# A change to a kernel

A Trainium2 kernel in Tile. Each change is traced through the code before it is run; then its result is given, and at the end why.

## The inputs

From the reference program:

~~~python
D_MODEL = 1024
BATCH = 1
SEQ = 1024
DEPTH = 2
N_MIXERS = 2
N_LRU = (DEPTH + 1) // 2
N_FOX = DEPTH // 2
D_RNN = D_MODEL
LRU_BLOCKS = 16
LRU_BLOCK_DIM = D_RNN // LRU_BLOCKS
CONV_WIDTH = 4
LRU_C = 8.0
N_HEADS = 16
HEAD_DIM = D_MODEL // N_HEADS
Q_BLOCK = 128
D_FF = 4 * D_MODEL
EPS = 1e-6
NEG_INF = -1e30
kernel_name = "hawk_fox_interleaved_trunk"
_drawn_inputs = setup_inputs
def setup_inputs(seed: int = 0) -> dict:
    key = jax.random.key(seed)
    ks = jax.random.split(key, 20)
    f32 = jnp.float32
    nrm = lambda k, shape, fan_in: jax.random.normal(k, shape, f32) * (fan_in ** -0.5)
    a0 = jax.random.uniform(ks[12], (N_LRU, D_RNN), f32, minval=0.9, maxval=0.999)
    return {
        "x": jax.random.normal(ks[0], (BATCH, SEQ, D_MODEL), f32),
        "mix_norm": 1.0 + 0.02 * jax.random.normal(ks[1], (DEPTH, D_MODEL), f32),
        "mlp_norm": 1.0 + 0.02 * jax.random.normal(ks[2], (DEPTH, D_MODEL), f32),
        "mlp_w1": nrm(ks[3], (DEPTH, D_MODEL, D_FF), D_MODEL),
        "mlp_w2": nrm(ks[4], (DEPTH, D_FF, D_MODEL), D_FF),
        "lru_w_in": nrm(ks[5], (N_LRU, D_MODEL, 2 * D_RNN), D_MODEL),
        "lru_conv_w": nrm(ks[6], (N_LRU, CONV_WIDTH, D_RNN), CONV_WIDTH),
        "lru_conv_b": 0.02 * jax.random.normal(ks[7], (N_LRU, D_RNN), f32),
        "lru_w_r": nrm(ks[8], (N_LRU, LRU_BLOCKS, LRU_BLOCK_DIM, LRU_BLOCK_DIM), LRU_BLOCK_DIM),
        "lru_b_r": 0.1 * jax.random.normal(ks[9], (N_LRU, LRU_BLOCKS, LRU_BLOCK_DIM), f32),
        "lru_w_i": nrm(ks[10], (N_LRU, LRU_BLOCKS, LRU_BLOCK_DIM, LRU_BLOCK_DIM), LRU_BLOCK_DIM),
        "lru_b_i": 0.1 * jax.random.normal(ks[11], (N_LRU, LRU_BLOCKS, LRU_BLOCK_DIM), f32),
        "lru_lambda": jnp.log(a0) - jnp.log1p(-a0),
        "lru_w_out": nrm(ks[13], (N_LRU, D_RNN, D_MODEL), D_RNN),
        "fox_w_in": nrm(ks[14], (N_FOX, D_MODEL, 3 * D_MODEL + N_HEADS), D_MODEL),
        "fox_b_f": jax.random.uniform(ks[15], (N_FOX, N_HEADS), f32, minval=1.0, maxval=6.0),
        "fox_q_gain": 1.0 + 0.02 * jax.random.normal(ks[16], (N_FOX, HEAD_DIM), f32),
        "fox_k_gain": 1.0 + 0.02 * jax.random.normal(ks[17], (N_FOX, HEAD_DIM), f32),
        "fox_w_out": nrm(ks[18], (N_FOX, D_MODEL, D_MODEL), D_MODEL),
    }
def setup_inputs(seed=0):
    import zlib
    import numpy as np
    out = dict(_drawn_inputs(seed))
    spreads = {}
    factors = {'mix_norm': 4.195,
     'lru_b_r': 5.683,
     'lru_b_i': 3.745,
     'fox_q_gain': 8.0,
     'fox_k_gain': 8.0,
     'mlp_norm': 3.873}
    for name, (base, spread) in spreads.items():
        noise = np.random.default_rng([zlib.crc32(name.encode()), seed]).standard_normal(out[name].shape)
        drawn = base * np.exp(spread * noise) if base else spread * noise
        out[name] = __import__('jax').numpy.asarray(drawn.astype(out[name].dtype))
    for name, factor in factors.items():
        out[name] = (out[name] * factor).astype(out[name].dtype)
    return out
~~~

## The kernel

This version passes the check below. Parts that the changes do not touch are left out, as marked.

~~~python
# ... lines 1 to 4 stand in the diff
from concourse.masks import make_identity
from concourse._compat import with_exitstack
F32 = mybir.dt.float32
F32R = mybir.dt.float32r
AF = mybir.ActivationFunctionType
ALU = mybir.AluOpType
PSUM = bass.MemoryType.PSUM
DRAM = bass.MemoryType.DRAM
P = 128
# ... lines 14 to 17 left out
def tile_trunk(
    ctx: ExitStack,
# ... lines 20 to 34 left out
    fox_w_in: bass.AP,
# ... lines 36 to 40 left out
):
    nc = tc.nc
    S = x.shape[1]
    D = x.shape[2]
    FF = mlp_w1.shape[2]
    NH = fox_b_f.shape[1]
    HD = D // NH
    HPT = P // HD
    KT = D // P
    TT = S // P
    H = S // 2
    HB = H // P
    NCH = FF // D
    HALVES = (slice(0, H), slice(H, S))
    const = ctx.enter_context(tc.tile_pool(name="const", bufs=1))
    dram = ctx.enter_context(tc.tile_pool(name="dram", bufs=1, space=DRAM))
    def scope(name, side=None):
        return tc.tile_pool(name=name, bufs=1, side=side, reuse_waits="tile")
    now = {}
    psum = ctx.enter_context(tc.tile_pool(name="psum", bufs=1, space=PSUM))
    BANKS = {"pj": (0, 1), "sc": (2, 3), "tp": (4, 5), "mn": (6,), "pv": (7,),
             "out": (0, 1, 2, 3, 6, 7, 4, 5)}
    taken = {}
    def bank(tag):
        if isinstance(tag, str):
# ... lines 66 to 75 stand in the diff
    ones_h = const.tile([P, P], F32R, name="ones_h")
    pcol = const.tile([P, 2 * P], F32, name="pcol")
    sp8 = const.tile([P, 2, KT], F32, name="sp8")
    eps = const.tile([P, 1], F32, name="eps")
    nc.gpsimd.memset(eps, EPS)
    rho = const.tile([P, S], F32, name="rho")
    unit = const.tile([P, 1], F32, name="unit")
    nc.gpsimd.memset(unit, 1.0)
# ... lines 84 to 109 stand in the diff
    def pair_tiles(pool, tag):
        return [
            (
                pool.tile([P, S], F32R, tag=f"{tag}h{k}", name=f"{tag}h{k}"),
                pool.tile([P, S], F32R, tag=f"{tag}l{k}", name=f"{tag}l{k}"),
            )
            for k in range(KT)
        ]
    def gain_split(dst, src, g, sl):
        xh, xl = dst
        nc.scalar.activation(xh[:, sl], src, AF.Identity, scale=g)
        nc.vector.scalar_tensor_tensor(
            xl[:, sl], src, g, xh[:, sl].bitcast(F32), ALU.mult, ALU.subtract
        )
    def sumsq_add(ssq, src, first, hf, tmp):
        acc = ssq[:, HALVES[hf]]
        if first:
            nc.scalar.activation(acc, src, AF.Square)
        else:
            sq = tmp("sq")
            nc.scalar.activation(sq, src, AF.Square)
            nc.gpsimd.tensor_tensor(acc, acc, sq, ALU.add)
    def rsqrt(dst, v, bias, tmp, table):
        t = tmp("rs")
        with tc.issue_after(table):
            nc.scalar.activation(t, v, AF.Ln, bias=bias)
            nc.scalar.activation(dst, t, AF.Exp, scale=-0.5)
        t = tmp("rs")
        nc.scalar.activation(t, dst, AF.Square)
        nc.vector.scalar_tensor_tensor(t, v, bias, t, ALU.add, ALU.mult)
        nc.vector.tensor_scalar(t, t, -0.5, 1.5, ALU.mult, ALU.add)
        nc.vector.tensor_tensor(dst, dst, t, ALU.mult)
    def ln_exp_table():
        return tc.keep_in_program_order(
            nc.scalar.preload_act_table_set("natural_log_exp_and_others")
        )
    def mean_bcast(sq, ones, tmp, tag="mn"):
# ... lines 147 to 159 stand in the diff
            tag = share.get(name, name)
            return pool.tile([P, H], dt, tag=tag, name=f"t_{name}", bufs=bufs.get(tag, 1))
        return tmp
# ... lines 163 to 170 stand in the diff
        tmp = temps(st, sq=2)
        xt = []
        def load_x(hf):
            for t in range(hf * HB, (hf + 1) * HB):
                xt.append(st.tile([P, D], F32, name=f"xt{t}"))
                nc.sync.dma_start(xt[t], x[0, t * P:(t + 1) * P, :])
        prows = []
        for i in range(2):
            prows.append(st.tile([P, P], F32, name=f"prow{i}"))
            nc.vector.memset(prows[i], 0.0)
        n_rows = [0, 0]
        def rows(i, name, *aps):
            cols[name] = i * P + n_rows[i]
            c0 = 0
            for ap in aps:
                n, w = ap.shape
                nc.scalar.dma_start(prows[i][n_rows[i]:n_rows[i] + n, c0:c0 + w], ap)
                c0 += w
            n_rows[i] += n
        def to_columns(i):
            ps = bank("mn")
# ... lines 192 to 199 left out
        first_w = [load_w(lru_w_in[0], 0, c0) for c0 in (D, 0)]
        load_x(1)
        rows(1, "mlp", mlp_norm.rearrange("l (k p) -> (l k) p", p=P))
# ... lines 203 to 210 left out
        nc.vector.memset(cst[:, 0, :], 1.0 / D)
        nc.vector.memset(cst[:, 1, :], 0.0)
        for j in range(HPT):
            hs_ = slice(j * HD, (j + 1) * HD)
            nc.vector.memset(cst[hs_, 1, hs_], 1.0 / HD)
        nc.vector.tensor_copy(ones_d, cst[:, 0, :])
        nc.vector.tensor_copy(ones_h, cst[:, 1, :])
        def lru_rates():
            lam = pcol[:, cols["lam"]:cols["lam"] + KT]
            s1 = st.tile([P, KT], F32, name="s1")
            s2 = st.tile([P, KT], F32, name="s2")
            s3 = st.tile([P, KT], F32, name="s3")
            s4 = st.tile([P, KT], F32, name="s4")
            nc.vector.scalar_tensor_tensor(s1, lam, -1.0, lam, ALU.mult, ALU.min)
            nc.scalar.activation(s1, s1, AF.Sigmoid)
            nc.vector.tensor_scalar(s2, s1, -1.0, 2.0, ALU.mult, ALU.add)
            nc.vector.reciprocal(s2, s2)
            nc.vector.tensor_tensor(s2, s2, s1, ALU.mult)
            nc.vector.tensor_tensor(s3, s2, s2, ALU.mult)
            n_terms = 10
            nc.vector.memset(s4, 2.0 / (2 * n_terms - 1))
            for j in range(n_terms - 2, -1, -1):
                nc.vector.tensor_tensor(s4, s4, s3, ALU.mult)
                nc.vector.tensor_scalar(s4, s4, 1.0, 2.0 / (2 * j + 1), ALU.mult, ALU.add)
            nc.vector.tensor_tensor(s4, s4, s2, ALU.mult)
            nc.vector.tensor_scalar(s1, lam, -1.0, 0.0, ALU.mult, ALU.max)
            nc.vector.tensor_tensor(s4, s4, s1, ALU.add)
            nc.vector.tensor_scalar(sp8[:, 0, :], s4, 8.0, None, ALU.mult)
            nc.vector.tensor_scalar(sp8[:, 1, :], s4, -8.0, None, ALU.mult)
        ssq = st.tile([P, S], F32, name="ssq")
        for hf in range(2):
            sl = HALVES[hf]
            xk = []
            for k in range(KT):
                ps = bank(("tp", "sc", "pv", "tp", "sc")[k % 5])
# ... lines 246 to 250 left out
                gain_split(acts[k], ps, col("mix", k), sl)
                xk.append(st.tile([P, H], F32, tag="xk", name="xk", bufs=2 * KT))
                nc.vector.tensor_copy(xk[k], ps)
                sumsq_add(ssq, xk[k], k == 0, hf, tmp)
                nc.sync.dma_start(x_sp[k][:, sl], xk[k])
            norm_rho(ssq, hf, tmp)
            if hf == 0:
                to_columns(1)
                lru_rates()
        for v, r0 in ((1.0, 0), (-1.0, 4)):
            rows_v = st.tile([NH, 2, S], F32, tag="pm", name="pm", bufs=2)
            nc.gpsimd.memset(rows_v, v)
# ... lines 263 to 283 stand in the diff
            nc.vector.tensor_tensor(t, a, b, ALU.subtract)
            return t
        yield "p1", x11
        yield "p2", x21
        t1 = made(x12, x11)
        yield "p5", t1
        t2 = made(x22, t1)
        yield "p6", t2
        yield "p7", made(x22, x12)
        yield "p3", x22
        yield "p4", made(x21, t2)
    def strassen(nd, load, right, evict, sp, n_s, behind=None):
# ... lines 296 to 310 stand in the diff
                return s2
            if p in ("p5", "p7"):
                return kept[u][0 if p == "p5" else 2]
            if p == "p3":
                a12 = raw(12, u)
                nc.vector.tensor_tensor(a12, a12, kept[u][1], ALU.subtract)
                return a12
            return raw({"p1": 11, "p2": 12, "p4": 22}[p], u)
        def new_banks(n):
            n_sets = 8 // nd
            s = (sets[0] + min(n, n_sets - 1)) % n_sets
            return [bank(s * nd + q) for q in range(nd)]
        banks = {}
        for p in PRODUCTS:
            if p in ("p1", "p2", "p5"):
                banks[p] = new_banks(("p1", "p2", "p5").index(p))
            else:
                banks[p] = banks["p5" if p == "p3" else "p1"]
            fresh = p in ("p1", "p2", "p5")
            for u in range(nu):
                src = left(p, u)
                w = weight_unit(src)
                for ii in range(ni):
                    i = u * ni + ii
                    x = right(p, i)
                    for q in range(nd):
                        c = (ii * nd + q) * P
                        wh, wl = w[:, 0, c:c + P], w[:, 1, c:c + P]
                        ps = banks[p][q]
                        go = dict(skip_group_check=not fresh)
                        nc.tensor.matmul(ps, wh, x[:, 0], start=fresh and i == 0, stop=False, **go)
                        nc.tensor.matmul(ps, wl, x[:, 0], start=False, stop=False, **go)
                        nc.tensor.matmul(ps, wh, x[:, 1], start=False, stop=i == NP - 1, **go)
# ... lines 344 to 347 left out
        sets[0] += min(3, 8 // nd - 1)
    def mixer_out(name, w2d, ys, g0, close):
        tu = ops_st.enter_context(scope(f"tu_{name}"))
        units = {
            p: [
                tu.tile([P, 2, H], F32R, name=f"u{p}{i}") if i < NP - 1 or p == "p1" else None
                for i in range(NP)
# ... lines 355 to 357 left out
        ssq = rho
        order = [i + a * NP for i in range(NP) for a in range(2)]
        ND = 3
        with scope(f"tp_{name}") as tp:
            tmp = temps(tp)
            xs, begun, last = {}, {}, None
            def prepare(i):
                for (a, hf), xd in xs.items():
                    nc.scalar.activation(
                        xd, xd, AF.Identity, scale=col("mlp", g0 + i + a * NP)
                    )
                new = lambda: tp.tile([P, H], F32, tag="t", name="t", bufs=3)
# ... lines 370 to 396 stand in the diff
                if n >= ND:
                    begin(d)
                a, i = divmod(d, NP)
                for hf in range(2):
# ... lines 401 to 407 stand in the diff
                    xs[a, hf] = xd
                if n % 2:
                    if i == NP - 1:
                        close()
                        last = ops_st.enter_context(scope(f"tv_{name}", "right"))
# ... lines 413 to 419 stand in the diff
            def norm():
                for hf in range(2):
                    norm_rho(rho, hf, lambda n, dt=F32: hp.tile(
                        [P, H], dt, tag="t", name=f"t_{n}", bufs=6), hf)
            for g in range(FF // (4 * P)):
                held, h = {}, {}
                def load(blk, u):
                    nh, kh = blk // 10 - 1, blk % 10 - 1
                    r, c = (kh * NP + 2 * u) * P, (4 * g + 2 * nh) * P
                    return w1[r:r + 2 * P, c:c + 2 * P].rearrange("(i p) n -> p i n", p=P)
                def store(p, q, t):
                    nc.sync.dma_start(hid[2 * g + q][PRODUCTS.index(p)], t)
                def hidden(key, q, c, hf):
                    t = hp.tile([P, H], F32, tag="h", name="h", bufs=8)
                    nc.vector.scalar_tensor_tensor(
                        t, c, 0.0, rho[:, HALVES[hf]], ALU.max, ALU.mult
# ... lines 436 to 438 left out
                def evict(p, q, ps):
                    if p in ("p1", "p6", "p5"):
                        held[p, q] = t = hp.tile([P, H], F32, tag="cp", name="cp", bufs=6)
                        nc.scalar.copy(t, ps)
# ... lines 443 to 445 left out
                    else:
                        t = held[{"p2": "p1", "p7": "p5", "p3": "p6"}[p], q]
                        nc.vector.tensor_tensor(t, ps, t, ALU.add)
                        hidden({"p2": 11, "p7": 22, "p3": 12}[p], q, t, p != "p2")
                    if p == "p4":
                        new = lambda: hp.tile([P, H], F32, tag="t", name="t", bufs=6)
                        for o, src in operand_sums(new, *(h[k, q] for k in (11, 12, 21, 22))):
                            store(o, q, src)
                strassen(2, load, lambda p, i: units[p][i], evict, sp, 2, None if g else norm)
        ops_st.close()
        between()
        with scope(f"t{layer}") as tp, scope(f"x{layer}") as xp, scope(f"q{layer}") as sp2:
            xs = [xp.tile([P, S], F32, name=f"x{d}") for d in range(KT)]
            sets[0] = 0
# ... lines 460 to 466 stand in the diff
                    j = NP * ch + u
                    r = (4 * (j // 2) + 2 * kh + j % 2) * P
                    return w2[r:r + P, nh * H:(nh + 1) * H].rearrange("(i p) n -> p i n", p=P)
# ... lines 470 to 476 stand in the diff
                    for n, hf, done in {
                        "p1": ((0, 0, False),), "p2": ((0, 0, True),), "p6": ((0, 1, False),),
                        "p5": ((1, 1, False),), "p7": ((1, 1, True),), "p3": ((0, 1, True),),
                        "p4": ((1, 0, True),),
                    }[p]:
                        d = q + n * NP
                        xd = xs[d][:, HALVES[hf]]
# ... lines 484 to 491 stand in the diff
        with scope("lru") as lp:
            def tmp(name, dt=F32):
                return lp.tile([P, S], dt, tag=name, name=f"l_{name}", bufs=1 + (name == "g"))
            graws = []
            for i in range(2):
                graws.append(lp.tile([P, 2, P], F32, name=f"graw{i}"))
                nc.gpsimd.memset(graws[i], 0.0)
            def gates(c, xc, xch, xcl, g, gh, gl):
                rg, ig = (tmp(bias) for bias in ("br", "bi"))
                for gi, (gt, bias) in enumerate(((rg, "br"), (ig, "bi"))):
                    for sl in HALVES:
                        ps = bank("tp")
# ... lines 504 to 510 left out
                a2 = tmp("a2")
                nc.scalar.activation(a2, rg, AF.Square)
                nc.vector.scalar_tensor_tensor(th, a2, 1.0, th, ALU.add, ALU.mult)
                nc.scalar.activation(th, th, AF.Sqrt)
                nc.gpsimd.tensor_tensor(ig, ig, xc, ALU.mult)
                nc.vector.tensor_tensor(ig, ig, th, ALU.mult)
                hs = tmp("hs")
                nc.vector.tensor_tensor_scan(hs, rg, ig, 0.0, ALU.mult, ALU.add)
                nc.vector.tensor_tensor(g, g, hs, ALU.mult)
                split_to(ys[c][0], ys[c][1], g)
            conv = None
            for c in range(KT):
                wx = load_w(lru_w_in[0], 0, D + c * P) if c else first_w[0]
                graw = graws[c % 2]
                for gi, gw in enumerate((lru_w_r, lru_w_i)):
                    for j in range(HPT):
                        js = slice(j * HD, (j + 1) * HD)
                        nc.sync.dma_start(graw[js, gi, js], gw[0, c * HPT + j])
                wg = load_w(lru_w_in[0], 0, c * P) if c else first_w[1]
                xp = lp.tile([P, 3 + S], F32, tag="xp", name="xp", bufs=1)
                nc.gpsimd.memset(xp[:, 0:3], 0.0)
                for hf in range(2):
                    ps = bank("pj")
                    project(ps, wx, acts, hf)
                    nc.vector.tensor_tensor(
                        xp[:, 3 + hf * H:3 + (hf + 1) * H], ps, rho[:, HALVES[hf]], ALU.mult
# ... lines 537 to 543 left out
                nc.vector.tensor_scalar(
                    xc, xp[:, 0:S], col("cw", c), col("cb", c), ALU.mult, ALU.add
                )
                for j in range(1, 4):
                    nc.vector.scalar_tensor_tensor(
                        xc, xp[:, j:j + S], col("cw", j * KT + c), xc, ALU.mult, ALU.add
# ... lines 550 to 552 left out
                g = tmp("g")
                for hf in range(2):
                    ps = bank("sc")
                    project(ps, wg, acts, hf)
                    nc.vector.tensor_tensor(g[:, HALVES[hf]], ps, rho[:, HALVES[hf]], ALU.mult)
                nc.scalar.activation(g, g, AF.Gelu_apprx_tanh)
# ... lines 559 to 566 stand in the diff
    def operands():
        now["a"] = a_st.enter_context(scope("a1", "right"))
        acts2.extend(pair_tiles(now["a"], "a"))
    def fin0(p, d, hf, xd, tmp):
        sl = HALVES[hf]
        gain_split(acts2[d], xd, col("mix", KT + d), sl)
# ... lines 573 to 583 stand in the diff
        mask = fp.tile([P, H], F32, name="mask")
        nc.gpsimd.memset(mask, 0.0)
        nc.gpsimd.affine_select(
            out=mask[:, H - P:], in_=mask[:, H - P:], compare_op=ALU.is_ge, fill=NEG,
            base=0, pattern=[[-1, P]], channel_multiplier=1,
        )
        gqk = fp.tile([P, 1], F32, name="gqk")
        nc.vector.tensor_copy(gqk, col("qkg"))
        nc.vector.tensor_scalar(gqk[:HD], gqk[:HD], HD ** -0.5, None, ALU.mult)
        table = ln_exp_table().ins
        def head_norm(ps, gain, hf):
            n = tmp("hn")
# ... lines 596 to 624 stand in the diff
                )
                nc.scalar.copy(k1[HD:, sl], n[HD:])
                nc.vector.tensor_tensor(
                    k1[:HD, sl], n[HD:], k1[HD:, sl].bitcast(F32), ALU.subtract
# ... lines 629 to 635 stand in the diff
            def half(hf):
                sl = HALVES[hf]
                ps = bank("pj")
                project(ps, w, acts2, hf)
                vn = tmp("sq")
                nc.vector.tensor_tensor(vn, ps, rho[:, sl], ALU.mult)
                pt = bank("mn")
                for b in range(HB):
                    nc.tensor.transpose(
                        pt[:, b * P:(b + 1) * P], vn[:, b * P:(b + 1) * P], ident
                    )
                src = pt.rearrange("p (b j d) -> p b j d", b=HB, j=HPT)
                for j in range(HPT):
                    vs = V[j][:, hf * HB:(hf + 1) * HB]
                    split_to(vs[:, :, 0, :], vs[:, :, 1, :], src[:, :, j, :])
            return V, half
        def softmax_rows(head, i):
            q1, q2, k1, k2 = head
            w = (i + 1) * P
            qs = slice(i * P, (i + 1) * P)
            E = fp.tile([P, S], F32, tag="E", name="E", bufs=4)
            mx = None
            cuts = [0, w] if w <= H else [0, min(H, w - 2 * P), w]
            for c0, c1 in zip(cuts, cuts[1:]):
                n = c1 - c0
                nn = max(n, 2 * P)
                ps = bank("sc")
                ks = slice(c0, c0 + nn)
                nc.tensor.matmul(ps[:, :nn], q1[:, qs], k1[:, ks], start=True, stop=False)
                nc.tensor.matmul(ps[:, :nn], q2[:, qs], k2[:, ks], start=False, stop=True)
                mc = fp.tile([P, 1], F32, tag="mx", name="mx", bufs=8)
                nc.vector.tensor_tensor_reduce(
                    E[:, c0:c1], ps[:, :n],
                    mask[:, H - n:] if c1 == w else zero.to_broadcast([P, n]),
                    -1.0, BIG if mx is None else mx, ALU.add, ALU.min, mc,
                )
                mx = mc
            den = fp.tile([P, 1], F32, tag="den", name="den", bufs=8)
            with tc.issue_after(table):
                nc.scalar.activation(
                    E[:, :w], E[:, :w], AF.Exp, bias=mx, scale=-1.0, accum_out=den
                )
            rden = fp.tile([P, 1], F32, tag="rden", name="rden", bufs=8)
            nc.vector.reciprocal(rden, den)
            nc.gpsimd.tensor_scalar(E[:, :w], E[:, :w], rden, 1.0, ALU.mult, ALU.mult)
            return E
        def transpose_rows(Es, b2, skip):
            pth = fp.tile([P, 2, 2, P], F32R, tag="pth", name="pth", bufs=PT_BUFS)
            ptl = fp.tile([P, 2, 2, P], F32R, tag="ptl", name="ptl", bufs=PT_BUFS)
            pt = bank("tp")
            for n, (bo, u) in enumerate(((1, 0), (1, 1), (0, 0), (0, 1))):
# ... lines 687 to 691 left out
            c0 = P if skip else 0
# ... lines 693 to 697 left out
            split_to(fh[:, c0:], fl[:, c0:], pt[:, c0:])
            return pth, ptl
        def weigh_values(po, V, pt, b2, first, last):
            for n, bo in enumerate((1, 0)):
                vb = V[:, 2 * b2 + bo].rearrange("p a d -> p (a d)")
                for m, src in enumerate(pt):
                    nc.tensor.matmul(
                        po[:, :2 * P], vb, src[:, n].rearrange("p u q -> p (u q)"),
                        start=first and n == 0 and m == 0, stop=last and n == 1 and m == 1,
                    )
        def put_out(h, g, po):
            lo = fp.tile([HD, 2 * P], F32, tag="lo", name="lo", bufs=2)
            nc.scalar.copy(lo, po[HD:, :2 * P])
            o = fp.tile([HD, 2 * P], F32, tag="o", name="o", bufs=2)
            nc.vector.tensor_tensor(o, po[:HD, :2 * P], lo, ALU.add)
            nc.sync.dma_start(
                o_sp[h // HPT, (h % HPT) * HD:(h % HPT + 1) * HD, g * 2 * P:(g + 1) * 2 * P], o
            )
        os_ = pair_tiles(now["a"], "a")
        def load_out(p):
            for sl in HALVES:
                o = tmp("hn")
                nc.sync.dma_start(o, o_sp[p][:, sl])
                split_to(os_[p][0][:, sl], os_[p][1][:, sl], o)
        heads, vals = {}, {}
        halves = {}
        def decay_rows(h):
# ... lines 725 to 758 stand in the diff
            nc.vector.scalar_tensor_tensor(lf, z, -1.0, z, ALU.mult, ALU.min)
            sig = nc.scalar.activation(lf, lf, AF.Sigmoid)
            with tc.issue_after(sig.ins):
                nc.scalar.activation(lf, lf, AF.Ln, scale=-1.0, bias=1.0)
            t = ln_exp_table().ins
            nc.vector.scalar_tensor_tensor(z, z, 0.0, lf, ALU.min, ALU.add)
            nc.vector.tensor_tensor_scan(
                lf, unit[:NH].to_broadcast([NH, S]), z, 0.0, ALU.mult, ALU.add
            )
            chi, clo = row("chi", F32R)[:NH], row("clo", F32R)[:NH]
            split_to(chi, clo, lf)
            nc.sync.dma_start(c_sp[:, 2], chi.bitcast(F32))
            nc.sync.dma_start(c_sp[:, 3], clo.bitcast(F32))
            return t
        def prepare(h, step):
# ... lines 774 to 785 stand in the diff
                        vals[p], halves["v"] = values(p)
                    halves["v"](hf)
        groups = [(h, g) for h in range(NH) for g in range(TT // 2)]
        rows_of = {}
        def scores(i):
            if i < len(groups):
                h, g = groups[i]
                rows_of[i] = [softmax_rows(heads[h], 2 * g + u) for u in range(2)]
        waiting = None
        def finish(w):
            if w is not None:
                h, g, b2, po, pt = w
# ... lines 798 to 817 stand in the diff
                    load_out(p)
            scores(i + 1)
            Es = rows_of.pop(i)
            po = bank("pv")
            for b2 in range(g + 1):
                pt = transpose_rows(Es, b2, b2 == g)
                finish(waiting)
# ... lines 825 to 831 stand in the diff
        late.append((d, hf, xd))
        if p not in ("p3", "p4"):
            return
        while late:
            d, hf, xd = late.pop(0)
            ps = bank(d % 4)
            for b in range(HB):
                nc.tensor.transpose(ps[:, b * P:(b + 1) * P], xd[:, b * P:(b + 1) * P], ident)
            y = tmp("sq")
            nc.scalar.copy(y, ps)
            nc.sync.dma_start(
# ... lines 843 to 849 stand in the diff
    "fox_b_f", "fox_q_gain", "fox_k_gain", "fox_w_out",
]
def kernel(**inputs):
    import numpy as _np
    import concourse.bacc as _bacc
    import concourse.tile as _tile
    from concourse import mybir as _mybir
    from concourse.bass_utils import run_bass_kernel_spmd as _run
    nc = _bacc.Bacc("TRN2", target_bir_lowering=False, num_devices=1)
    arrays, args = {}, []
    for name in _INS:
        a = _np.ascontiguousarray(inputs[name])
        arrays[f"in_{name}_dram"] = a
        args.append(
            nc.dram_tensor(
                f"in_{name}_dram", a.shape, _mybir.dt.from_np(a.dtype), kind="ExternalInput"
            ).ap()
        )
    shape = tuple(inputs["x"].shape)
    args.append(nc.dram_tensor("out_0_dram", shape, F32, kind="ExternalOutput").ap())
# ... lines 870 to 873 left out
~~~

## The check

Each version is built for the chip and then run in the instruction-level simulator with its race detector on. The run must end, and the outputs must be finite and agree with the reference within bounds. A version can fail by a data race, a semaphore race, a deadlock, NaN or inf, wrong values, a read of memory that it has not written, or a refusal by the build. The simulator fills memory that was never written with NaN and refuses most reads of bytes that still belong to an earlier tile. Tile gives a tile its slot at its first write; tiles of one tag take their slots in the order in which the code first writes them, while other ready work may be reordered; a deadlock over slots is found when the kernel is built. The race detector takes semaphore waits and drains, with what follows from them, as order. Queue order serves between TensorE's matmuls and transposes, except in the row-tile case below; on another engine it does not order a compute instruction's write after an earlier compute instruction's read, whatever the distance. It also counts as data races, when nothing orders them, two engines on one PSUM bank and 32-partition quadrant, reads included; two matmuls from different row tiles of one tiling mode into one bank and quadrant; and two Pool instructions in which different Q7 cores both read or both write the same 16 partitions, the cores being counted from each operand's start partition. A wait on an engine's compute instruction covers its earlier compute instructions. Most reads of SBUF or PSUM bytes last written under another tensor's name are refused, padding included.

## Change 1, to the kernel above

~~~diff
--- before.py
+++ after.py
@@ -1,4 +1,4 @@
-from contextlib import ExitStack, contextmanager
+from contextlib import ExitStack
 import concourse.bass as bass
 import concourse.tile as tile
 from concourse import mybir
@@ -66,10 +66,6 @@
             n = taken[tag] = taken.get(tag, -1) + 1
             tag = BANKS[tag][n % len(BANKS[tag])]
         return psum.tile([P, H], F32, tag=f"b{tag}", name=f"ps_b{tag}", bufs=1)
-    @contextmanager
-    def weights(name):
-        with scope(f"w_{name}") as now["w"]:
-            yield
     ident = const.tile([P, P], F32, name="ident")
     make_identity(nc, ident)
     ones_d = const.tile([P, P], F32R, name="ones_d")
@@ -84,26 +80,46 @@
     x_sp = dram.tile([KT, P, S], F32, name="x_sp")
     o_sp = dram.tile([KT, P, S], F32, name="o_sp")
     c_sp = dram.tile([NH, 6, S], F32, name="c_sp")
-    def split_w(raw):
-        wh = now["w"].tile([P, KT, P], F32R, tag="wh", name="wh", bufs=2)
-        wl = now["w"].tile([P, KT, P], F32R, tag="wl", name="wl", bufs=2)
-        nc.scalar.copy(wh, raw)
-        nc.gpsimd.tensor_tensor(wl, raw, wh.bitcast(F32), ALU.subtract)
-        return wh, wl
-    def load_w(w2d, r0, c0):
-        raw = now["w"].tile([P, KT, P], F32, tag="raw", name="raw", bufs=2)
-        nc.sync.dma_start(
-            raw, w2d[r0:r0 + D, c0:c0 + P].rearrange("(k p) n -> p k n", p=P)
-        )
-        return split_w(raw)
-    def project(ps, w, acts, hf):
-        wh, wl = w
-        sl = HALVES[hf]
-        n = len(acts)
-        for k, (xh, xl) in enumerate(acts):
-            nc.tensor.matmul(ps, wh[:, k, :], xh[:, sl], start=k == 0, stop=False)
-            nc.tensor.matmul(ps, wl[:, k, :], xh[:, sl], start=False, stop=False)
-            nc.tensor.matmul(ps, wh[:, k, :], xl[:, sl], start=False, stop=k == n - 1)
+    turn = [0]
+    def raw_unit(src, pool=None, bufs=4):
+        t = (pool or wpool).tile([P, H], F32, tag="raw", name="wraw", bufs=bufs)
+        nc.sync.dma_start(t.rearrange("p (i n) -> p i n", n=src.shape[2]), src)
+        return t
+    def split_unit(src, hl, sub=None):
+        nc.scalar.copy(hl[:, 0], src)
+        (sub or nc.vector).tensor_tensor(hl[:, 1], src, hl[:, 0].bitcast(F32), ALU.subtract)
+        return hl
+    def weight_unit(src, shared=True):
+        turn[0] += 1
+        eng = nc.vector if shared and turn[0] % 7 in (1, 3, 5) else nc.gpsimd
+        hl = wpool.tile([P, 2, H], F32R, tag="whl", name="whl", bufs=4)
+        return split_unit(src, hl, eng)
+    def load_w(w2d, r0, *c0s, shared=False):
+        n = P // len(c0s)
+        ws = []
+        for u in range(2):
+            r = r0 + u * KT // 2 * P
+            if len(c0s) == 1:
+                t = raw_unit(
+                    w2d[r:r + H, c0s[0]:c0s[0] + P].rearrange("(k p) n -> p k n", p=P)
+                )
+            else:
+                t = wpool.tile([P, H], F32, tag="raw", name="wraw", bufs=4)
+                for j, c0 in enumerate(c0s):
+                    nc.sync.dma_start(
+                        t.rearrange("p (k j n) -> p k j n", j=len(c0s), n=n)[:, :, j],
+                        w2d[r:r + H, c0:c0 + n].rearrange("(k p) n -> p k n", p=P),
+                    )
+            ws.append(weight_unit(t, shared))
+        return ws
+    def project(ps, ws, acts, hf, ks=range(KT)):
+        for k in ks:
+            w, c = ws[k // (KT // 2)], k % (KT // 2) * P
+            wh, wl = w[:, 0, c:c + P], w[:, 1, c:c + P]
+            xh, xl = (a[:, HALVES[hf]] for a in acts[k])
+            nc.tensor.matmul(ps, wh, xh, start=k == 0, stop=False)
+            nc.tensor.matmul(ps, wl, xh, start=False, stop=False)
+            nc.tensor.matmul(ps, wh, xl, start=False, stop=k == KT - 1)
     def split_to(hi, lo, src):
         nc.scalar.copy(hi, src)
         nc.vector.tensor_tensor(lo, src, hi.bitcast(F32), ALU.subtract)
@@ -147,13 +163,15 @@
         sh = tmp("sh", F32R)
         sl = tmp("sl", F32R)
         split_to(sh, sl, sq)
-        ps = bank(tag)
-        nc.tensor.matmul(ps, ones, sh, start=True, stop=False)
-        nc.tensor.matmul(ps, ones, sl, start=False, stop=True)
-        return ps
+        def sums():
+            ps = bank(tag)
+            tc.keep_in_program_order(nc.tensor.matmul(ps, ones, sh, start=True, stop=False))
+            nc.tensor.matmul(ps, ones, sl, start=False, stop=True)
+            return ps
+        return sums
     def norm_rho(ssq, hf, tmp, tag="mn"):
         sl = HALVES[hf]
-        ps = mean_bcast(ssq[:, sl], ones_d, tmp, tag)
+        ps = mean_bcast(ssq[:, sl], ones_d, tmp, tag)()
         rsqrt(rho[:, sl], ps, eps, tmp, ln_exp_table().ins)
     def temps(pool, share={}, **bufs):
         def tmp(name, dt=F32):
@@ -163,8 +181,8 @@
     cols = {}
     nc.scalar.preload_act_table_set("natural_log_exp_and_others")
     ops_st = ctx.enter_context(ExitStack())
+    wpool = ctx.enter_context(scope("w"))
     first_st = ctx.enter_context(ExitStack())
-    first_st.enter_context(weights("first"))
     apool = first_st.enter_context(scope("a0"))
     acts = pair_tiles(apool, "a")
     with scope("start") as st:
@@ -263,21 +281,7 @@
             nc.scalar.dma_start(c_sp[:, r0:r0 + 2], rows_v)
     PRODUCTS = ("p1", "p2", "p6", "p5", "p7", "p3", "p4")
     NP = KT // 2
-    turn, sets = [0], [0]
-    def split_unit(pool, tag, bufs, src, sub=None, hl=None):
-        if hl is None:
-            hl = pool.tile([P, 2, H], F32R, tag=tag, name=tag, bufs=bufs)
-        nc.scalar.copy(hl[:, 0], src)
-        (sub or nc.vector).tensor_tensor(hl[:, 1], src, hl[:, 0].bitcast(F32), ALU.subtract)
-        return hl
-    def raw_unit(src):
-        t = now["w"].tile([P, H], F32, tag="raw", name="wraw", bufs=6)
-        nc.sync.dma_start(t.rearrange("p (i n) -> p i n", n=src.shape[2]), src)
-        return t
-    def weight_unit(src):
-        turn[0] += 1
-        eng = nc.gpsimd if turn[0] % 7 in (0, 2, 4, 6) else nc.vector
-        return split_unit(now["w"], "whl", 5, src, eng)
+    sets = [0]
     def operand_sums(tile, x11, x12, x21, x22):
         def made(a, b):
             t = tile()
@@ -296,15 +300,15 @@
         ni = 4 // nd
         nu = NP // ni
         kept = {}
-        def raw(blk, u):
-            return raw_unit(load(blk, u))
+        def raw(blk, u, *where):
+            return raw_unit(load(blk, u), *where)
         def total(tag, a, b, op):
             t = sp.tile([P, H], F32, tag=tag, name=tag, bufs=n_s)
             nc.vector.tensor_tensor(t, a, b, op)
             return t
         def left(p, u):
             if p == "p6":
-                a21, a22, a11 = raw(21, u), raw(22, u), raw(11, u)
+                a21, a22, a11 = (raw(blk, u, sp, 4) for blk in (21, 22, 11))
                 s1 = total("s1", a21, a22, ALU.add)
                 s2 = total("s2", s1, a11, ALU.subtract)
                 kept[u] = s1, s2, total("s3", a11, a21, ALU.subtract)
@@ -370,27 +374,13 @@
                 for p, src in operand_sums(new, xs[0, 0], xs[0, 1], xs[1, 0], xs[1, 1]):
                     if units[p][i] is None:
                         units[p][i] = last.tile([P, 2, H], F32R, name=f"u{p}{i}")
-                    split_unit(None, None, None, src, hl=units[p][i])
+                    split_unit(src, units[p][i])
             def begin(d):
-                ws = []
-                for u in range(2):
-                    r = u * NP * P
-                    ws.append(weight_unit(raw_unit(
-                        w2d[r:r + NP * P, d * P:(d + 1) * P].rearrange("(k p) n -> p k n", p=P)
-                    )))
+                ws = load_w(w2d, 0, d * P, shared=True)
                 ps = [bank("out") for hf in range(2)]
                 begun[d] = ws, ps
                 for hf in range(2):
-                    out_part(d, hf, range(KT - 1))
-            def out_part(d, hf, ks):
-                ws, ps = begun[d]
-                for k in ks:
-                    w, c = ws[k // NP], k % NP * P
-                    wh, wl = w[:, 0, c:c + P], w[:, 1, c:c + P]
-                    yh, yl = (y[:, HALVES[hf]] for y in ys[k])
-                    nc.tensor.matmul(ps[hf], wh, yh, start=k == 0, stop=False)
-                    nc.tensor.matmul(ps[hf], wl, yh, start=False, stop=False)
-                    nc.tensor.matmul(ps[hf], wh, yl, start=False, stop=k == KT - 1)
+                    project(ps[hf], ws, ys, hf, range(KT - 1))
             for d in order[:ND]:
                 begin(d)
             for n, d in enumerate(order):
@@ -401,7 +391,7 @@
                     sl = HALVES[hf]
                     xd = tp.tile([P, H], F32, tag="x", name="x", bufs=4)
                     nc.sync.dma_start(xd, x_sp[d][:, sl])
-                    out_part(d, hf, [KT - 1])
+                    project(begun[d][1][hf], begun[d][0], ys, hf, [KT - 1])
                     nc.vector.tensor_tensor(xd, begun[d][1][hf], xd, ALU.add)
                     nc.sync.dma_start(x_sp[d][:, sl], xd)
                     sumsq_add(ssq, xd, d == 0, hf, tmp)
@@ -413,7 +403,7 @@
                     prepare(i)
         return units
     hid = [dram.tile([7, P, H], F32, name=f"hid{j}") for j in range(FF // (2 * P))]
-    def mlp(layer, units, final, between, after):
+    def mlp(layer, units, final, between):
         w1, w2 = mlp_w1[layer], mlp_w2[layer]
         with scope(f"s{layer}") as sp, scope(f"h{layer}") as hp:
             sets[0] = 1
@@ -460,7 +450,7 @@
             def load_x(n, hf):
                 for d in range(n * NP, (n + 1) * NP):
                     nc.sync.dma_start(xs[d][:, HALVES[hf]], x_sp[d][:, HALVES[hf]])
-            tmp = temps(xp, {"sh": "sq", "sl": "sq", "rs": "sq"}, sq=3)
+            tmp = temps(xp, sq=3)
             for ch in range(NCH):
                 def load(blk, u):
                     nh, kh = blk // 10 - 1, blk % 10 - 1
@@ -470,7 +460,7 @@
                 def right(p, i):
                     t = tp.tile([P, H], F32, tag="traw", name="traw", bufs=6)
                     nc.sync.dma_start(t, hid[NP * ch + i][PRODUCTS.index(p)])
-                    return split_unit(tp, "thl", 6, t)
+                    return split_unit(t, tp.tile([P, 2, H], F32R, tag="thl", name="thl", bufs=6))
                 def evict(p, q, ps):
                     if ch == q == 0 and p in ("p1", "p2", "p6", "p7"):
                         load_x(*{"p1": (0, 0), "p2": (0, 1), "p6": (1, 1), "p7": (1, 0)}[p])
@@ -484,8 +474,6 @@
                         nc.vector.tensor_tensor(xd, ps, xd, ALU.add)
                         if done and ch == NCH - 1:
                             final(p, d, hf, xd, tmp)
-                    if p == "p3" and q == 3 and ch == NCH - 1:
-                        after(tmp)
                 strassen(4, load, right, evict, sp2, 4)
     with ExitStack() as ys_st:
         ys = pair_tiles(ys_st.enter_context(scope("ys", "right")), "b")
@@ -559,8 +547,6 @@
                 conv = c, xc, xch, xcl, g, gh, gl
             gates(*conv)
         first_st.close()
-        mw_st = ctx.enter_context(ExitStack())
-        mw_st.enter_context(weights("m0"))
         units = mixer_out("b0", lru_w_out[0], ys, 0, ys_st.close)
     a_st = ctx.enter_context(ExitStack())
     acts2, begun = [], set()
@@ -573,11 +559,10 @@
         sumsq_add(rho, xd, hf not in begun, hf, tmp)
         begun.add(hf)
         nc.sync.dma_start(x_sp[d][:, sl], xd)
-    mlp(0, units, fin0, operands, lambda tmp: norm_rho(rho, 1, tmp, 2))
-    mw_st.close()
+    mlp(0, units, fin0, operands)
     PT_BUFS = 3
-    PREP_AT = (0, 1, 3)
-    with weights("fox"), scope("fox") as fp:
+    PREP_AT = (0, 1, 2, 3)
+    with scope("fox") as fp:
         tmp = temps(fp, {"rs": "sh", "hf": "sl"}, hn=2, sq=2, sh=2)
         zero = fp.tile([P, 1], F32, name="zero")
         nc.gpsimd.memset(zero, 0.0)
@@ -596,29 +581,30 @@
             nc.vector.tensor_tensor(n, ps, rho[:, HALVES[hf]], ALU.mult)
             sq = tmp("sq")
             nc.scalar.activation(sq, n, AF.Square)
-            f = tmp("hf")
-            pm = mean_bcast(sq, ones_h, tmp)
-            rsqrt(f, pm, eps, tmp, table)
-            nc.vector.scalar_tensor_tensor(n, n, gain, f, ALU.mult, ALU.mult)
-            return n
+            sums = mean_bcast(sq, ones_h, tmp)
+            def rest():
+                pm = sums()
+                f = tmp("hf")
+                rsqrt(f, pm, eps, tmp, table)
+                nc.vector.scalar_tensor_tensor(n, n, gain, f, ALU.mult, ALU.mult)
+                return n
+            return rest
         def query_key(h):
-            raw = now["w"].tile([P, KT, P], F32, tag="raw", name="raw", bufs=2)
-            for j in range(2):
-                c0 = j * D + h * HD
-                nc.sync.dma_start(
-                    raw[:, :, j * HD:(j + 1) * HD],
-                    fox_w_in[0][:, c0:c0 + HD].rearrange("(k p) n -> p k n", p=P),
-                )
-            w = split_w(raw)
+            w = load_w(fox_w_in[0], 0, h * HD, D + h * HD)
             q1, q2, k1, k2 = (
                 fp.tile([np_, S], F32R, tag=n, name=n, bufs=3)
                 for n, np_ in (("q1", P), ("q2", HD + 4), ("k1", P), ("k2", HD + 4))
             )
-            def half(hf):
-                sl = HALVES[hf]
+            rest = {}
+            def begin(hf, between=None):
                 ps = bank("pj")
                 project(ps, w, acts2, hf)
-                n = head_norm(ps, gqk, hf)
+                if between:
+                    between(hf)
+                rest[hf] = head_norm(ps, gqk, hf)
+            def end(hf):
+                sl = HALVES[hf]
+                n = rest[hf]()
                 nc.scalar.copy(q1[:HD, sl], n[:HD])
                 nc.vector.tensor_tensor(
                     q2[:HD, sl], n[:HD], q1[:HD, sl].bitcast(F32), ALU.subtract
@@ -629,7 +615,7 @@
                 )
                 nc.sync.dma_start(q1[HD:, sl].bitcast(F32), q1[:HD, sl].bitcast(F32))
                 nc.sync.dma_start(k2[:HD, sl].bitcast(F32), k1[HD:, sl].bitcast(F32))
-            return (q1, q2, k1, k2), half
+            return (q1, q2, k1, k2), begin, end
         def values(p):
             w = load_w(fox_w_in[0], 0, 2 * D + p * P)
             V = [fp.tile([P, TT, 2, HD], F32R, tag="v", name="v", bufs=4) for j in range(HPT)]
@@ -725,34 +711,35 @@
             _, q2, _, k2 = heads[h]
             nc.sync.dma_start(q2[HD:, :].bitcast(F32), c_sp[h, 2:6])
             nc.sync.dma_start(k2[HD:, :].bitcast(F32), c_sp[h, 0:4])
+        def row(name, dt=F32):
+            return fp.tile([P, S], dt, tag="E", name=name, bufs=4)
         def decay():
-            raw = now["w"].tile([P, KT, P], F32, tag="raw", name="raw", bufs=2)
+            Q = 32
+            M = Q + NH
+            raw = row("raw")[:, :KT * M].rearrange("p (k m) -> p k m", m=M)
             nc.vector.memset(raw, 0.0)
             nc.sync.dma_start(
                 raw[:, :, :NH], fox_w_in[0][:, 3 * D:].rearrange("(k p) n -> p k n", p=P)
             )
-            Q = 32
-            w = now["w"].tile([P, KT, P], F32R, tag="wh", name="wf", bufs=2)
+            w = row("wf", F32R)[:, :KT * M].rearrange("p (k m) -> p k m", m=M)
             nc.scalar.copy(w, raw)
             nc.gpsimd.tensor_tensor(
-                w[:, :, Q:Q + NH], raw[:, :, :NH], w[:, :, :NH].bitcast(F32), ALU.subtract
+                w[:, :, Q:M], raw[:, :, :NH], w[:, :, :NH].bitcast(F32), ALU.subtract
             )
-            def row(name, dt=F32):
-                return fp.tile([P, S], dt, tag="E", name=name, bufs=4)
             z = row("z")[:NH]
             for hf in (1, 0):
-                if hf == 0:
-                    norm_rho(rho, 0, tmp)
                 sl = HALVES[hf]
                 ps = bank("pj")
                 for k, a2 in enumerate(acts2):
                     for m in range(2):
                         nc.tensor.matmul(
-                            ps, w[:, k, :], a2[m][:, sl],
+                            ps[:M], w[:, k, :], a2[m][:, sl],
                             start=k == 0 and m == 0, stop=k == KT - 1 and m == 1,
                         )
-                nc.scalar.copy(z[:, sl], ps[Q:Q + NH])
+                nc.scalar.copy(z[:, sl], ps[Q:M])
                 nc.vector.tensor_tensor(z[:, sl], ps[:NH], z[:, sl], ALU.add)
+            return z
+        def decay_sums(z):
             nc.vector.tensor_tensor(z, z, rho[:NH], ALU.mult)
             nc.vector.tensor_scalar(z, z, 1.0, col("bf")[:NH], ALU.mult, ALU.add)
             lf = row("lf")[:NH]
@@ -774,12 +761,14 @@
             if h >= NH:
                 return
             if step == 0:
-                heads[h], halves["qk"] = query_key(h)
+                heads[h], halves["begin"], halves["end"] = query_key(h)
                 if h > 1:
                     decay_rows(h)
             if step < 2:
-                halves["qk"](step)
-            else:
+                halves["begin"](step)
+            if step in (1, 2):
+                halves["end"](step - 1)
+            if step > 2:
                 p, hf = divmod(h + 1, HPT)
                 if p < NH // HPT:
                     if hf == 0:
@@ -798,20 +787,25 @@
                 weigh_values(po, vals[h // HPT][h % HPT], pt, b2, b2 == 0, b2 == g)
                 if b2 == g:
                     put_out(h, g, po)
-        heads[0], first_qk = query_key(0)
-        first_qk(1)
-        table = decay()
-        first_qk(0)
+        heads[0], first_qk, end_qk = query_key(0)
+        rho_of = lambda hf: norm_rho(rho, hf, tmp)
+        first_qk(1, rho_of)
+        z = decay()
+        end_qk(1)
+        first_qk(0, rho_of)
+        table = decay_sums(z)
         vals[0], first_v = values(0)
-        for hf in range(2):
-            first_v(hf)
-        for hf in range(2):
-            prepare(1, hf)
-            decay_rows(hf)
+        first_v(0)
+        end_qk(0)
+        first_v(1)
+        for step in range(3):
+            prepare(1, step)
+        for h in range(2):
+            decay_rows(h)
         scores(0)
         for i, (h, g) in enumerate(groups):
-            for step in range(3):
-                if g == PREP_AT[step] and (h > 0 or step == 2):
+            for step in range(4):
+                if g == PREP_AT[step] and (h > 0 or step == 3):
                     prepare(h + 1, step)
             if h == NH - 1 and g == 1:
                 for p in range(KT - 1):
@@ -825,7 +819,6 @@
                 waiting = (h, g, b2, po, pt)
         finish(waiting)
         load_out(KT - 1)
-    mw_st.enter_context(weights("m1"))
     units = mixer_out("b1", fox_w_out[0], os_, KT, a_st.close)
     late = []
     def fin1(p, d, hf, xd, tmp):
@@ -843,7 +836,7 @@
                 out[0, HALVES[hf], d * P:(d + 1) * P].rearrange("(b p) n -> p b n", p=P),
                 y.rearrange("p (b n) -> p b n", b=HB),
             )
-    mlp(1, units, fin1, lambda: None, lambda tmp: None)
+    mlp(1, units, fin1, lambda: None)
 _INS = [
     "x", "mix_norm", "mlp_norm", "mlp_w1", "mlp_w2", "lru_w_in", "lru_conv_w", "lru_conv_b",
     "lru_w_r", "lru_b_r", "lru_w_i", "lru_b_i", "lru_lambda", "lru_w_out", "fox_w_in",
~~~

### Trace

1. Hunks, in order.
- Import of `contextmanager` dropped; `weights` removed.
- `split_w` and the old `load_w`/`project` removed. New `raw_unit`, `split_unit`, `weight_unit`, `load_w`, `project` on `wpool` tags "raw" (4 x 2 KiB) and "whl" (4 x 4 KiB).
- `mean_bcast` splits at once and returns `sums`, which holds the bank and the two matmuls, the first in `keep_in_program_order`; `norm_rho` calls it.
- `wpool` entered before `first_st`.
- Strassen: p6 raws move to pool `sp`, tag "raw", 4 slots.
- `mixer_out`: `begin` uses `load_w` and `project`.
- `mlp`: `after` removed; `temps(xp, sq=3)`; `right` calls `split_unit`.
- `mw_st` removed; `PREP_AT` has four entries.
- `head_norm` returns `rest`; `query_key` returns `begin` and `end`.
- `decay` split into `decay` and `decay_sums`, its weights on tag "E", 48 columns.
- `prepare` has four steps; the opening sequence is reordered; `mixer_out("b1")` and the final `mlp` call follow suit.

2. Does the two-column `load_w` lay weights out as `project` reads them? `n` = 64, `r` = 0 or 512. The view `p (k j n)` has k = 4, j = 2, n = 64, so `[:, :, j]` is [128, 4, 64], the shape of the source. Unit u, tile k, head part j sits at column k*128 + j*64. `project` takes unit `k // 4` and `c = k % 4 * 128`. For k = 0, 3, 7: unit 0 column 0, unit 0 column 384, unit 1 column 384. Both DMAs fill all 512 columns before `split_unit` reads them. Correct.

3. Accumulation in `mixer_out`: `project(..., range(KT - 1))` starts at k = 0, and `[KT - 1]` stops at k = 7, on the bank kept in `begun[d]`. The group opens once and closes once.

4. "whl" slots at the start: `first_w` takes four of four. In the LRU loop, c = 1 loads `wx` after c = 0's projections of `first_w[0]` have been written in the code, and those need only that unit, `acts` and bank "pj". The oldest slots go free first. In p6, three raws per u take `sp`'s four slots and are read by `total` at once. Neither place holds a cycle.

5. `decay`: "E" tiles are raw, wf, z, lf, chi, clo on four slots. raw and wf are last read in `decay`, before chi and clo. Views of 8*48 = 384 columns fit in 1024. `memset` covers the view of raw, the copy covers wf, then columns 32 to 47 are overwritten. `ps[:M]` has 48 partitions; `ps[Q:M]` starts at 32 and is copied by ScalarE. All bytes are written before they are read.

6. Now the split of `head_norm`. Tags in the fox scope: `temps(fp, {"rs": "sh", "hf": "sl"}, hn=2, sq=2, sh=2)` with `bufs.get(tag, 1)`. So "hn", "sq" and "sh" have two slots, while "sl" has one. Tag "sl" carries both `sl` of `mean_bcast` and `f = tmp("hf")` of `rest`. Bank "mn" is `(6,)`, a single slot.

7. Opening sequence for head 0: `first_qk(1, rho_of)` runs `norm_rho` in full, then writes sh, sl for half 1. `decay` uses no "sl". `end_qk(1)` runs `sums`, then writes f. `first_qk(0, rho_of)` runs a full `norm_rho`, and writes sl for half 0; `first_v(0)` uses "sq" and bank 6; `end_qk(0)` writes f. First writes on "sl" are then: rho sl, sl(1), f(1), rho sl, sl(0), f(0). Each is last read before the next is written in the code. This part runs through.

8. `prepare(1, step)` for step 0, 1, 2: step 0 does `halves["begin"](0)`; step 1 does `halves["begin"](1)` and then `halves["end"](0)`; step 2 does `halves["end"](1)`. `begin` calls `head_norm`, which calls `mean_bcast`, and `split_to(sh, sl, sq)` stands outside `sums`. First writes on "sl" are therefore sl(0), sl(1), f(0), f(1), in one slot.

9. Can sl(1) get the slot? sl(0) is read by `nc.tensor.matmul(ps, ones, sl, ...)` in `sums` of half 0, which the code has after sl(1)'s write. That matmul does not depend on sl(1): it needs sh(0), sl(0) and bank 6. Its partner is held in program order behind the projections of half 1, and they use bank "pj" and weights only. Other ready work may be moved ahead, so the matmul can run and sl(0) is freed. The suspicion closes for sl(1).

10. Can f(0) get the slot? Its first write is `nc.scalar.activation(dst, t, AF.Exp, scale=-0.5)` in `rsqrt`. The slot is now sl(1)'s, as the tag's first writes keep code order. sl(1) is freed only after the second matmul of `sums` for half 1. That matmul writes a new tile in bank 6, so it needs the half 0 tile `pm` released.

11. When is pm(0) released? Its readers in `rsqrt` are the `Ln` activation and `nc.vector.scalar_tensor_tensor(t, v, bias, t, ALU.add, ALU.mult)`, with v = pm(0). The latter's t comes from `nc.scalar.activation(t, dst, AF.Square)`, and dst is f(0).

12. The circle is: f(0) waits for sl(1) to be freed; sl(1) waits for the half 1 matmul; that matmul waits for bank 6, held by pm(0); pm(0) waits for a read that needs f(0). "sh" with two slots does not help, and no reordering breaks it, since every link is a data need or a one-slot tag. The old code had the tag order sl(0), f(0), sl(1), f(1), where each tile ends before the next begins.

13. Remaining places. `xp` temps no longer share: "sh", "sl" and "rs" are requested there only by a `norm_rho`, and the `after` call that made it is gone. `norm_rho` now runs in fox for both halves before each head 0 `head_norm`, and before `decay_sums` reads `rho[:NH]`. `PREP_AT` (0, 1, 2, 3) fits the four groups per head.

14. Forecast: the layouts, groups and "E" rows hold. The one-slot tag "sl" closes a cycle with one-slot bank 6 at `prepare(1, 1)`, on every schedule, and it should be found while the kernel is built.

Verdict before the run: it deadlocks (chance of passing: 4 in 100).

### Result

The version deadlocked.

~~~text
DeadlockException: Deadlock detected!
Tile ps_b6_8642 (needed by I-8643, InstMatmult from kernel.py::168) is waiting for a slot of tag 'b6' of pool 'psum' (bufs=1); all of that tag's slots are held by ps_b6_8623.
Tile t_hf_8626 (needed by I-8629, InstActivation from kernel.py::152) is waiting for a slot of tag 'sl' of pool 'fox' (bufs=1); all of that tag's slots are held by t_sl_8620.
Tile t_hn_9035 (needed by I-9036, InstTensorTensor from kernel.py::581) is waiting for a slot of tag 'hn' of pool 'fox' (bufs=2); all of that tag's slots are held by t_hn_8582, t_hn_8615.
Tile ps_b1_9299 (needed by I-9300, InstMatmult from kernel.py::120) is waiting for a slot of tag 'b1' of pool 'psum' (bufs=1); all of that tag's slots are held by ps_b1_9010.
Tile ps_b0_9434 (needed by I-9435, InstMatmult from kernel.py::120) is waiting for a slot of tag 'b0' of pool 'psum' (bufs=1); all of that tag's slots are held by ps_b0_9085.
Tile whl_9725 (needed by I-9726, InstTensorCopy from kernel.py::89) is waiting for a slot of tag 'whl' (without tag= or offset=, a tile's tag is its name) of pool 'w' (bufs=4); all of that tag's slots are held by whl_8865, whl_8870, whl_9419, whl_9425.
Tile wraw_10276 (needed by I-10277, InstDMACopy from kernel.py::109) is waiting for a slot of tag 'raw' of pool 'w' (bufs=4); all of that tag's slots are held by wraw_9723, wraw_9728, wraw_9852, wraw_9858.
If the tiles on a line above must be live at the same time, raise bufs= for their tag or give some of them another tag.
  line 863, in kernel: with _tile.TileContext(nc) as tc:
~~~

## Trying a fix

Step 12 found it: `t_hf_8626` is f(0), `t_sl_8620` sl(1), `ps_b6_8623` pm(0) and `ps_b6_8642` the half 1 sums; the other lines follow. f must leave one-slot "sl". Tag "sq" has equal-sized slots freed by each split, costs no space and keeps the new interleaving.

~~~diff
--- before.py
+++ after.py
@@ -564,5 +564,5 @@
     PREP_AT = (0, 1, 2, 3)
     with scope("fox") as fp:
-        tmp = temps(fp, {"rs": "sh", "hf": "sl"}, hn=2, sq=2, sh=2)
+        tmp = temps(fp, {"rs": "sh", "hf": "sq"}, hn=2, sq=2, sh=2)
         zero = fp.tile([P, 1], F32, name="zero")
         nc.gpsimd.memset(zero, 0.0)
~~~

Tag "sq" now runs sq(0), sq(1), f(0), f(1); f(0) takes the slot that sq(0) left, so pm(0) is released and the half 1 sums follow. sl(1) still relies on the half 0 matmul moving ahead, which the failed build already managed. No bytes are added to a nearly full SBUF. The risk is a second fault later, in the loop over heads or in the space of another scope. Chance of passing: 79 in 100.

The patched version passed the check.

The run confirms that moving f to "sq" removes the circular wait, and that sl(1) can still get the one slot of "sl"; the patched version was not run on a chip. The patch cures the fault and keeps the overlap. It gives up some slack on "sq", where f now takes turns with the squares and with `vn`. The try says that f must leave "sl", which is too strict: a second slot for "sl", at 2 KiB more per partition, would break the circle too, and so would ending half 0 before half 1's `head_norm` in `prepare`. Whether the extra slot fits was not checked.

## Why change 1 failed

The rule that decides the case is the check's own: tiles of one tag are first written in the order in which the code writes them, so the build deadlocks when all slots of a tag are held by tiles whose release needs, directly or through other waits, the tile that waits for a slot. The slot counts come from `temps` and `BANKS`. Before the change, `head_norm` ran from the split to the last read of f in one call, so each half was done with "sl" before the next half wrote it.

On a chip. The build stops while the instructions are being ordered, so no program exists and nothing reaches a chip.

The trace in hindsight. Steps 8 to 12 decided it. The message does not name the halves; that the patched version passed with only f's tag changed bears out their pairing.

Step 9 says the projections of half 1 "use bank "pj" and weights only". `project(ps, w, acts2, hf)` also reads `acts2`; this changes nothing in the cycle.

The result settles the doubt of step 9: "sl" is held by `t_sl_8620`, so sl(1) got its slot. The opening sequence of step 7 and the layouts of steps 2 to 5 also stand in the patched version.

To carry over. When a helper is split into begin and end so that two halves overlap, list the first writes on each tag in the new code order, PSUM banks included. Check for each tile that at least one slot of its tag can be freed without that tile or a later one of the tag. Tags with one slot leave the least room.
